# A change to a kernel

A Trainium2 kernel in Tile for eight cores. Each change is traced through the code before it is run; then its result is given, and at the end why.

## The inputs

From the reference program:

~~~python
D_MODEL = 1024
BATCH = 1
SEQ = 128
DEPTH = 1
DEC_BATCH = 1
DEC_SEQ = 1024
PAST_LEN = 128
GRID_W = 64
N_FOURIER_GROUPS = 4
FOURIER_GROUP = D_MODEL // 8
D_FOURIER = N_FOURIER_GROUPS * FOURIER_GROUP
N_HEADS = 8
QK_NOPE = D_MODEL // 16
QK_ROPE = D_MODEL // 32
V_DIM = D_MODEL // 16
Q_RANK = D_MODEL // 4
KV_RANK = D_MODEL // 8
D_ATTN = N_HEADS * V_DIM
ROPE_THETA = 10000.0
EPS = 1e-6
Q_BLOCK = 128
SPLITS = (D_FOURIER, D_FOURIER, Q_RANK, KV_RANK, QK_ROPE, D_ATTN, D_MODEL, D_MODEL)
D_IN = 2 * D_FOURIER + Q_RANK + KV_RANK + QK_ROPE + D_ATTN + 2 * D_MODEL
kernel_name = 'fnet_mla_gated_hybrid_dit_step'
_drawn_inputs = setup_float32
def setup_float32(seed: int = 0) -> dict:
    key = jax.random.key(0)
    ks = jax.random.split(key, 20)
    f32 = jnp.float32
    def nrm(k, shape, scale=1.0):
        return jax.random.normal(k, shape, dtype=f32) * scale
    return {
        'x_prompt': nrm(ks[0], (BATCH, SEQ, D_MODEL)),
        'x_sample': nrm(ks[1], (DEC_BATCH, DEC_SEQ, D_MODEL)),
        'cache_ckv': nrm(ks[2], (DEC_BATCH, DEPTH, PAST_LEN, KV_RANK)),
        'cache_krope': nrm(ks[3], (DEC_BATCH, DEPTH, PAST_LEN, QK_ROPE)),
        'c': nrm(ks[4], (DEC_BATCH, D_MODEL)),
        'c_ctx': nrm(ks[5], (D_MODEL,)),
        'w_ada': nrm(ks[6], (DEPTH, D_MODEL, 3 * D_MODEL), 0.5 * D_MODEL ** -0.5),
        'b_ada': nrm(ks[7], (DEPTH, 3 * D_MODEL), 0.02),
        'w_in': nrm(ks[8], (DEPTH, D_MODEL, D_IN), D_MODEL ** -0.5),
        'q_norm_g': 1.0 + nrm(ks[9], (DEPTH, Q_RANK), 0.02),
        'w_uq': nrm(ks[10], (DEPTH, Q_RANK, N_HEADS * (QK_NOPE + QK_ROPE)), Q_RANK ** -0.5),
        'kv_norm_g': 1.0 + nrm(ks[11], (DEPTH, KV_RANK), 0.02),
        'w_ukv': nrm(ks[12], (DEPTH, KV_RANK, N_HEADS * (QK_NOPE + V_DIM)), KV_RANK ** -0.5),
        'w_f_out': nrm(ks[13], (DEPTH, D_FOURIER, D_MODEL), D_FOURIER ** -0.5),
        'w_a_out': nrm(ks[14], (DEPTH, D_ATTN, D_MODEL), D_ATTN ** -0.5),
        'w_out': nrm(ks[15], (DEPTH, D_MODEL, D_MODEL), D_MODEL ** -0.5),
        'final_norm_g': 1.0 + nrm(ks[16], (D_MODEL,), 0.02),
    }
def setup_float32(seed=0):
    import zlib
    import numpy as np
    out = dict(_drawn_inputs(seed))
    spreads = {}
    factors = {'cache_ckv': 8.0,
     'cache_krope': 8.0,
     'q_norm_g': 8.0,
     'w_uq': 3.951,
     'final_norm_g': 2.857}
    for name, (base, spread) in spreads.items():
        noise = np.random.default_rng([zlib.crc32(name.encode()), seed]).standard_normal(out[name].shape)
        drawn = base * np.exp(spread * noise) if base else spread * noise
        out[name] = __import__('jax').numpy.asarray(drawn.astype(out[name].dtype))
    for name, factor in factors.items():
        out[name] = (out[name] * factor).astype(out[name].dtype)
    return out
def setup_inputs():
    return {k: jnp.asarray(v).astype(jnp.bfloat16) for k, v in setup_float32(0).items()}
~~~

## The kernel

This version passes the check below. Parts that the changes do not touch are left out, as marked.

~~~python
import numpy as np
import concourse.bass as bass
import concourse.tile as tile
from concourse import mybir
from concourse.libnrt import PhysicalAddress
from concourse.kernels.custom_comms.operand import get_peer_info
ALLC = ("core_a", "core_b", "hbm")
G = [list(range(8))]
F32 = mybir.dt.float32
F16 = mybir.dt.float16
BF = mybir.dt.bfloat16
AF = mybir.ActivationFunctionType
ALU = mybir.AluOpType
EPS = 1e-6
QSCALE = 96.0 ** -0.5
def input_shard_spec():
    return {
        "x_prompt": (None, ALLC, None),
        "x_sample": (None, ALLC, None),
        "w_ada": (None, None, ALLC),
        "b_ada": (None, ALLC),
        "w_ukv": (None, None, ("core_a", "core_b")),
    }
def _tables():
    f16 = np.float16
    ident = np.eye(128)
# ... lines 27 to 53 left out
    pr = np.zeros((2, 128, 2, 64), f16)
# ... lines 55 to 74 left out
def _chip(arm):
    base = arm.logical - arm.logical % 8
    cores = [PhysicalAddress(arm.pa.node_id, arm.pa.rid, pnc) for pnc in range(8)]
    return arm.logical % 8, {q.to_logical() - base: q for q in cores}
def kernel(tc, ins, outs):
# ... lines 80 to 84 left out
    V, A, P, T = nc.vector, nc.scalar, nc.gpsimd, nc.tensor
    from contextlib import ExitStack
    with ExitStack() as st:
        sb = st.enter_context(tc.sbuf_pool(name="sb", bufs=1))
# ... lines 89 to 92 left out
        po = st.enter_context(tc.psum_pool(name="po", bufs=1))
        st.enter_context(tc.manual_schedule())
        def mm(dt=F32, n=512):
            return pmm.tile([128, n], dt, name="mm", tag="mm")
        def m2(dt=F32, n=512):
            return psm.tile([128, n], dt, name="m2", tag="ps")
        def pi(ap):
            return ap.rearrange("q (p i) -> q p i", p=2)
        def ip(ap):
            return ap.rearrange("q (i p) -> q p i", p=2)
        modA = sb.tile([128, 8, 6], F32, name="modA")
        ckvA = sb.tile([128, 8, 144], F16, name="ckvA")
        K = [sb.tile([128, 8, 144], F16, name=f"K{a}") for a in range(2)]
        Kc = [sb.tile([128, 128], F16, name=f"Kc{a}") for a in range(2)]
        Qs = sb.tile([128, 2, 8, 64], F16, name="Qs")
        Qp = sb.tile([128, 2, 8, 8], F16, name="Qp")
        uR = sb.tile([128, 8, 144], BF, name="uR")
        XR = sb.tile([128, 8, 144], BF, name="XR")
        H = sb.tile([128, 2, 8, 160], F16, name="H")
        Mr = sb.tile([128, 8, 144], BF, name="Mr")
        yA = [sb.tile([128, 8, 256], BF, name=f"yA{h}") for h in range(4)]
        yP = sb.tile([128, 8, 65], F32, name="yP")
        xpA = sb.tile([16, 8, 128], BF, name="xpA")
        mgpA = sb.tile([128, 8, 8, 16], BF, name="mgpA")
        hT = H[:, 0]
        cc = st.enter_context(tc.collective(replica_groups=G, shared_outs=[xpA[:], modA[:], ckvA[:], K[0][0:96], K[1][0:96], Qs[0:96], Qp[0:96], uR[:], XR[:], H[:, 1], Mr[:], mgpA[:], *[t[:] for t in yA], yP[:]], sems=19))
        S = list(cc.sems)
        def gather(out, in_, pat, a2a=False):
            s = S.pop(0)
            inc = cc.remote_dma_broadcast_einops(out, in_, remote_sem=s, **({"rearrange": pat} if a2a else {"repeat": pat}))
            cc.wait_inc(s, inc, acquire=[out])
        def to_peer(out, in_):
            s = S.pop(0)
            for arm in tc.SwitchCoreId([mybir.EngineType.Pool], n=128):
                r, chip = _chip(arm)
                i = get_peer_info(arm.pa, chip[r ^ 1])
                cc.remote_dma(out, in_, remote_sem=s, pid=i.peer_pid, routing_id=i.peer_routing_id, dma_engine_mask=i.peer_dma_mask)
                cc.wait_inc(s, bin(i.peer_dma_mask).count("1"), acquire=[out])
        def to_root(first, pairs):
            ss_ = [S.pop(0) for _ in range(1 + len(pairs))]
            for arm in tc.SwitchCoreId([mybir.EngineType.Pool], n=128):
                r, chip = _chip(arm)
                i = get_peer_info(arm.pa, chip[0])
                mask = {n: bin(get_peer_info(q, chip[0]).peer_dma_mask).count("1") for n, q in chip.items()}
                for k, (s, (out, in_)) in enumerate(zip(ss_, [first] + pairs)):
                    if r or k == 0:
                        cc.remote_dma(out[:, r, :], in_, remote_sem=s, pid=i.peer_pid, routing_id=i.peer_routing_id, dma_engine_mask=i.peer_dma_mask)
                    if r == 0:
                        cc.wait_inc(s, sum(c for n, c in mask.items() if n or k == 0), acquire=[out])
        hist = []
        def sync_dep(a, b):
            tc.add_manual_dep(a.ins, b.ins.name, mybir.DependencyInfo(mybir.DependencyClass.Sync, mybir.DependencyReason.DATA), reason="pace")
        def load(out, in_, lag=2, after=None):
            d = nc.sync.dma_start(out=out, in_=in_)
            if lag and len(hist) >= lag:
                sync_dep(d, hist[-lag])
            if after is not None:
                sync_dep(d, after)
            hist.append(d)
        winv = ins["w_in"][0].rearrange("(k p) n -> p k n", p=128)
        def wtile(name, n, tag=None):
            return sb.tile([128, 8, n], BF, name=name, tag=tag or name)
        xt = sb.tile([128, 1024], BF, name="xt")
        xp = sb.tile([128, 128], BF, name="xp")
        cs = sb.tile([128, 2, 8], BF, name="cs")
        wada = sb.tile([128, 8, 384], BF, name="wada", tag="wada")
        bada = sb.tile([128, 3], BF, name="bada")
        cst = sb.tile([128, 512], F16, name="cst")
# ... lines 161 to 170 left out
        ident, dftc = cst[:, 0:128], cst[:, 256:512]
        wlr = wtile("wlr", 416)
        load(wlr[:, 0:4, :], winv[:, 0:4, 1024:1440], 0)
        pid = nc.sync.partition_id()
        par = nc.sync.snap(pid % 2)
        onc = sb.tile([128, 2, 128], BF, name="onc")
        wrm = sb.tile([128, 512], BF, name="wrm")
        epsT = sb.tile([128, 1], F32, name="epsT")
        ss = sb.tile([128, 2], F32, name="ss")
        nm = sb.tile([128, 138], F16, name="nm")
        nmv = nm[:, 0:10].rearrange("p (a c) -> p a c", a=2)
        Vt = sb.tile([128, 10, 2, 65], BF, name="Vt")
        V.memset(wrm[:], 1.0)
        V.memset(epsT[:], EPS)
        blk = sb.tile([128, 128], F32, name="blk")
        P.memset(blk[:], 1.0)
        for base, a, b in ((0, -8, 1), (7, 8, -1)):
            P.affine_select(blk[:].rearrange("p (g i) -> p g i", i=8), blk[:].rearrange("p (g i) -> p g i", i=8), pattern=[[a, 16], [0, 8]], compare_op=ALU.is_ge, fill=0.0, base=base, channel_multiplier=b)
        P.memset(H[:, 0, :, 144:160], 0.0)
        P.memset(yP[:], 0.0)
        kr0 = sb.tile([128, 144], F16, name="kr0", tag="kr0")
        onp = sb.tile([128, 2, 64], F16, name="onp")
        c16 = sb.tile([128, 256], F16, name="c16")
        P.memset(kr0[0:96], 0.0)
        P.memset(onp[0:64], 0.0)
        P.memset(c16[:, 160:256], 0.0)
        def warm(n):
            pw_ = po.tile([128, 512], F32, name="pwarm", tag="pr")
            for _ in range(n):
                T.matmul(pw_[:], wrm[:, 0:128], wrm[:], start=True, stop=True)
        warm(8)
        ex = sb.tile([128, 2, 8], F32, name="ex")
        A.activation(ex[:], cs[:], AF.Exp, scale=-1.0)
        V.tensor_scalar(ex[:], ex[:], 1.0, None, ALU.add)
        V.reciprocal(ex[:], ex[:])
        sc16 = sb.tile([128, 8, 2], F16, name="sc16")
        V.tensor_tensor(sc16[:].rearrange("p k c -> p c k"), ex[:], cs[:], ALU.mult)
        V.memset(onc[:, 0], 1.0 / 128)
        V.memset(onc[:, 1], 1.0 / 256)
# ... lines 210 to 212 left out
        def rows(t, v):
            ap = t[96:97] if v else t[96:128]
            if len(ap.shape) > 2:
                ap = ap.rearrange("p r c -> p (r c)") if len(ap.shape) == 3 else ap.rearrange("p a r c -> p (a r c)")
            P.memset(ap.bitcast(F32), one2 if v else 0.0)
# ... lines 218 to 221 left out
        junk = sb.tile([128, 1024], BF, name="junk")
        rs = sb.tile([128, 2], F32, name="rs")
        A.activation(junk[:, 0:128], xp[:], AF.Square, accum_out=ss[:, 1:2])
        A.activation(junk[:], xt[:], AF.Square, accum_out=ss[:, 0:1])
        rsa = A.activation(rs[:, 0:1], ss[:, 0:1], AF.Ln, scale=1.0 / 1024, bias=epsT[:])
        A.activation(rs[:, 0:1], rs[:, 0:1], AF.Exp, scale=-0.5)
        xhp = sb.tile([128, 128], F16, name="xhp")
        pss = pst.tile([128, 512], F32, name="pss", tag="s2")
        T.matmul(pss[:, 0:1], blk[:], ss[:, 1:2], start=True, stop=True)
        A.activation(rs[:, 1:2], pss[:, 0:1], AF.Ln, scale=1.0 / 1024, bias=epsT[:])
        A.activation(rs[:, 1:2], rs[:, 1:2], AF.Exp, scale=-0.5)
        pa = mm()
        for kh in range(2):
# ... lines 235 to 239 left out
        mods = sb.tile([128, 3, 2], F32, name="mods")
        madd = V.tensor_tensor(mods[:], pa[:, 0:6].rearrange("p (i c) -> p i c", c=2), bada[:].unsqueeze(2).broadcast_to([128, 3, 2]), ALU.add)
        gather(modA[:], mods[:].rearrange("p i c -> p (i c)"), "R p f -> S p R f")
        xh = sb.tile([128, 1024], F16, name="xh", tag="xh")
        for h in range(2):
            V.tensor_scalar(xh[:, 512 * h:512 * h + 512], xt[:, 512 * h:512 * h + 512], rs[:, 0:1], None, ALU.mult)
        rs_t = sb.tile([128, 153], F32, name="rs_t")
        load(wlr[:, 4:8, :], winv[:, 4:8, 1024:1440], 0, rsa)
        load(rs_t[:], rs_d[bass.ds(pid, 1)].rearrange("a p c -> (a p) c"), 0)
        rope, sg, sel = rs_t[:, 0:144], rs_t[:, 144:145], rs_t[:, 145:153]
        kg = sb.tile([128, 3], BF, name="kg")
        nc.sync.dma_start(out=kg[:, 0:1], in_=ins["kv_norm_g"][0].rearrange("(k p) -> p k", p=128))
        nc.sync.dma_start(out=kg[:, 1:3], in_=ins["q_norm_g"][0].rearrange("(k p) -> p k", p=128))
        wu = wtile("wu", 512)
        def load_w(t, c0, lag=2, step=None, after=None, hs=(0, 1)):
            for h in hs:
                if step is None:
                    src = winv[:, :, c0 + 256 * h:c0 + 256 * h + 256]
                else:
                    src = winv[:, :, bass.ds(nc.sync.snap(par * step + c0 + 256 * h), 256)]
                load(t[:, :, 256 * h:256 * h + 256], src, lag, after)
        load_w(wu, 0, 0, None, None, (0,))
        wuq = sb.tile([128, 2, 8, 96], BF, name="wuq", tag="wuq")
# ... lines 263 to 265 left out
        tab = sb.tile([128, 2432], F16, name="tab")
# ... lines 267 to 270 left out
        wfa = sb.tile([128, 4, 1024], BF, name="wfa")
        def load_fa(name):
            nc.sync.dma_start(out=wfa[:], in_=ins[name][0].rearrange("(k p) n -> p k n", p=128))
        gB = sb.tile([128, 1024], BF, name="gB", tag="wada")
        wop = sb.tile([128, 8, 128], BF, name="wop", tag="wlr")
        xps = sb.tile([16, 8, 128], BF, name="xps", tag="wuq")
        xpc = sb.tile([128, 128], BF, name="xpc")
        gPo = sb.tile([128, 128], BF, name="gPo")
        wo = sb.tile([128, 8, 1024], BF, name="wo")
        wov = ins["w_out"][0].rearrange("(k p) n -> p k n", p=128)
        pts = []
        for h in range(2):
# ... lines 283 to 285 left out
            for k in range(4):
                d0 = (2 * k + h) * 128
                T.transpose(pv[:, k, :], xh[:, d0:d0 + 128], ident)
        ptp = pst.tile([128, 1024], F16, name="ptp", tag="s2")
        V.tensor_scalar(xhp[:], xp[:], rs[:, 1:2], None, ALU.mult)
        T.transpose(ptp[:, 0:128], xhp[:], ident)
        warm(4)
        mv = modA[:].rearrange("p r (i c) -> p (r i) c", c=2)
        sc1 = sb.tile([128, 8, 2], F32, name="sc1")
        V.tensor_scalar(sc1[:], mv[:, 8:16, :], 1.0, None, ALU.add)
        tpm = sb.tile([128, 8, 16], F32, name="tpm", tag="tpm")
        V.tensor_tensor(tpm[:], ptp[:, 0:128].rearrange("q (t k) -> q k t", k=8), sc1[:, :, 1:2].broadcast_to([128, 8, 16]), ALU.mult)
        V.tensor_tensor(hT[:, :, 128:144].rearrange("q k (p i) -> q k p i", p=2), tpm[:].rearrange("q k (i p) -> q k p i", p=2),
                        mv[:, 0:8, 1:2].unsqueeze(3).broadcast_to([128, 8, 2, 8]), ALU.add)
        for kk in range(8):
            pv = pts[kk % 2][:, kk // 2]
            if kk % 2 == 0:
                hv = V.tensor_scalar(pi(hT[:, kk, 0:128]), ip(pv), sc1[:, kk, 0:1], mv[:, kk, 0:1], ALU.mult, ALU.add)
            else:
                A.activation(pi(hT[:, kk, 0:128]), ip(pv), AF.Identity, scale=sc1[:, kk, 0:1], bias=mv[:, kk, 0:1])
        gBc = sb.tile([128, 8, 128], F16, name="gBc", tag="gBc")
        gRow = sb.tile([128, 1024], F16, name="gRow", tag="xh")
        def g_bc(h):
            P.tensor_scalar(gBc[:, 4 * h:4 * h + 4], mv[:, 16 + 4 * h:20 + 4 * h, 0:1].broadcast_to([128, 4, 128]), 0.5, None, ALU.mult)
        g_bc(0)
        load_w(wz, 512, 0, 928, hv, (0,))
        cch = sb.tile([128, 160], BF, name="cch")
        nc.sync.dma_start(out=cch[:, 0:128], in_=ins["cache_ckv"][0, 0])
        nc.sync.dma_start(out=cch[:, 128:160], in_=ins["cache_krope"][0, 0])
        wukv = sb.tile([128, 2, 128], BF, name="wukv")
        nc.sync.dma_start(out=wukv[:], in_=ins["w_ukv"][0].rearrange("p (a e) -> p a e", a=2))
        nc.sync.dma_start(out=cst[:, 256:512], in_=cst_d[:, 256:512])
        to_peer(H[:, 1], H[:, 0])
        g_bc(1)
        wr = sb.tile([128, 2, 8, 128], BF, name="wr")
        for (d, s) in ((104, 64), (120, 80)):
            P.tensor_copy(wr[:, :, :, d:d + 8], wuq[:, :, :, s:s + 8])
        kgf = sb.tile([128, 3], F32, name="kgf")
        wkv = sb.tile([128, 2, 2, 64], BF, name="wkv")
        wk_ap = wkv[:, 0].rearrange("c a e -> c (a e)")
        wv_ap = wkv[:, 1].rearrange("c a e -> c (a e)")
        cT = sb.tile([128, 128], F16, name="cT")
        pl = m2()
        pk = m2()
        KO = (1, 0, 3, 2, 5, 4, 7, 6)
        for k in KO:
# ... lines 332 to 335 left out
        sq = sb.tile([128, 432], BF, name="sq")
        A.activation(sq[:, 144:432], pl[:, 144:432], AF.Square)
        A.activation(sq[:, 0:144], pl[:, 0:144], AF.Square)
        krs = sb.tile([32, 144], F16, name="krs")
        kt1 = sb.tile([32, 144], F32, name="kt1")
        kt2 = sb.tile([32, 144], F32, name="kt2")
        V.tensor_copy(kr0[96:128], pk[96:128, 0:144])
        V.tensor_copy(kgf[:], kg[:])
        V.tensor_tensor(kt1[:], pk[96:128, 0:144], rope[0:32, :], ALU.mult)
        uS = sb.tile([128, 4, 2, 144], BF, name="uS")
        def u_part(h, pu=None, ts=(0, 1)):
            pu = mm() if pu is None else pu
            for t in ts:
                g = 2 * h + t
                for k in range(8):
                    T.matmul(pu[:, t * 144:(t + 1) * 144], wu[:, k, g * 128:(g + 1) * 128], hT[:, k, 0:144], start=(k == 0), stop=(k == 7))
            return pu
        def u_evac(h, pu):
            A.copy(uS[:, 2 * h:2 * h + 2, 0, :], pu[:, 0:288].rearrange("p (a c) -> p a c", a=2))
        def u_dup(h):
            P.tensor_copy(uS[:, 2 * h:2 * h + 2, 1, :], uS[:, 2 * h:2 * h + 2, 0, :])
        pn = pst.tile([128, 512], F32, name="pn", tag="s2")
        pn2 = m2()
        pr_ = pst.tile([128, 512], F32, name="pr_", tag="s2")
        T.matmul(pn[:, 144:288], onc[:, 1], sq[:, 144:288], start=True, stop=False)
        T.matmul(pn[:, 144:288], onc[:, 1], sq[:, 288:432], start=False, stop=True)
        T.matmul(pn2[:, 0:144], onc[:, 0], sq[:, 0:144], start=True, stop=True)
        pu0 = u_part(0)
        T.matmul(pr_[:, 0:144], cst[:, 128:256], kr0[:], start=True, stop=True)
        pgr = []
        def g_row(h):
            pgr.append(m2())
            for k in range(4):
                T.matmul(pgr[h][:, k * 128:(k + 1) * 128], gBc[:, 4 * h + k, :], ident, start=True, stop=True)
        g_row(0)
        rl = sb.tile([128, 288], F32, name="rl", tag="rl")
        A.activation(rl[:, 144:288], pn[:, 144:288], AF.Ln, bias=epsT[:])
        A.activation(rl[:, 144:288], rl[:, 144:288], AF.Exp, scale=-0.5)
        A.activation(rl[:, 0:144], pn2[:, 0:144], AF.Ln, bias=epsT[:])
        A.activation(rl[:, 0:144], rl[:, 0:144], AF.Exp, scale=-0.5)
        for (d, s) in ((96, 72), (112, 88)):
            A.activation(wr[:, :, :, d:d + 8], wuq[:, :, :, s:s + 8], AF.Copy, scale=-1.0)
        u_evac(0, pu0)
        A.preload_act_table_set("exp_and_others")
        ckvn = sb.tile([128, 144], F16, name="ckvn")
        cqn = sb.tile([128, 2, 144], F16, name="cqn")
        for t in range(2):
            V.scalar_tensor_tensor(cqn[:, t, :], pl[:, 144 * (t + 1):144 * (t + 2)], kgf[:, t + 1:t + 2], rl[:, 144:288], ALU.mult, ALU.mult)
        for h in range(2):
            V.tensor_copy(wr[:, :, 4 * h:4 * h + 4, 0:96], wuq[:, :, 4 * h:4 * h + 4, :])
        kvn = V.scalar_tensor_tensor(ckvn[:], pl[:, 0:144], kgf[:, 0:1], rl[:, 0:144], ALU.mult, ALU.mult)
        V.tensor_tensor(kt2[:], pr_[0:32, 0:144], rope[32:64, :], ALU.mult)
        krl = V.tensor_tensor(krs[:], kt1[:], kt2[:], ALU.add)
        gather(ckvA[:], ckvn[:], "R q c -> S q R c")
        gather(K[0][64:96], krs[:], "R q c -> S q R c")
# ... lines 391 to 393 left out
        qs = sb.tile([96, 8, 2, 64], F16, name="qs")
        qsp = sb.tile([96, 8, 2, 8], F16, name="qsp")
        def sp(ap):
            return ap[:, :, 0:128].rearrange("q a (p i) -> q a p i", p=2)
        def prm(ap):
            return ap[:, :, 128:144].rearrange("q a (p i) -> q a p i", p=2)
        pqs = []
        for j in range(4):
            pq = mm() if j == 0 else (pst.tile([128, 512], F32, name="pq", tag="s2") if j < 3 else m2())
# ... lines 403 to 407 left out
        qts = [sb.tile([128, 2, 144], F16, name=f"qt{j}") for j in range(4)]
        qt2 = [sb.tile([96, 2, 144], F16, name=f"qu{j}") for j in range(4)]
        def q_mult(j):
            V.tensor_tensor(qts[j][64:128], pqs[j][64:128], rope[64:128, :].unsqueeze(1).broadcast_to([64, 2, 144]), ALU.mult)
        qlast = [None]
        def q_rest(j):
            qo = qs[:, 2 * j:2 * j + 2].rearrange("q p a i -> q a p i")
            qpo = qsp[:, 2 * j:2 * j + 2].rearrange("q p a i -> q a p i")
            (A.copy, P.tensor_copy, A.copy, V.tensor_copy)[j](qt2[j][64:96], qts[j][96:128])
            A.activation(qo[0:64], sp(pqs[j][0:64]), AF.Copy, scale=QSCALE)
            A.activation(qpo[0:64], prm(pqs[j][0:64]), AF.Copy, scale=QSCALE)
            qlast[:] = [V.tensor_tensor(qo[64:96], sp(qts[j][64:96]), sp(qt2[j][64:96]), ALU.add)]
            P.tensor_tensor(qpo[64:96], prm(qts[j][64:96]), prm(qt2[j][64:96]), ALU.add)
        q_mult(0)
        for j in range(4):
# ... lines 423 to 434 left out
            load_fa("w_f_out")
        with cmp.Else():
            load_fa("w_a_out")
        for h in range(4):
            load(wo[:, 2 * h:2 * h + 2, :], wov[:, 2 * h:2 * h + 2, :])
        load(wop[:], ins["w_out"][0].rearrange("(k p) (r n) -> r p k n", p=128, r=8)[bass.ds(pid, 1)].rearrange("a p k n -> (a p) k n"))
        load(gPo[:], ins["final_norm_g"].rearrange("(r n) -> r n", r=8)[bass.ds(pid, 1)].broadcast_to([128, 128]))
        load(gB[:], ins["final_norm_g"][:].unsqueeze(0).broadcast_to([128, 1024]))
        gather(Qs[0:96], qs[:], "R q S a i -> S q a R i", a2a=True)
        gather(Qp[0:96], qsp[:], "R q S a i -> S q a R i", a2a=True)
        gPc = sb.tile([128, 8], F32, name="gPc")
        gps = sb.tile([128, 1], F32, name="gps")
        sz = sb.tile([128, 4, 2, 144], BF, name="sz")
        tg = sb.tile([128, 8, 2, 144], F16, name="tg")
        hx = [H[:, :, k, 0:144] for k in range(8)]
        def fillers():
            for g in range(4):
                pz = mm()
                for k in range(8):
                    if k == 4:
                        yield
                    T.matmul(pz[:, 0:288], wz[:, k, g * 128:(g + 1) * 128], hx[k], start=(k == 0), stop=(k == 7))
                tz = wk.tile([128, 288], F32, name="tz")
                A.activation(tz[:], pz[:, 0:288], AF.Tanh, scale=0.5)
                zc = wk.tile([128, 288], BF, name="zc")
                A.copy(zc[:], pz[:, 0:288])
                P.tensor_scalar(tz[:], tz[:], 1.0, None, ALU.add)
                P.tensor_tensor(sz[:, g].rearrange("p o c -> p (o c)"), tz[:], zc[:], ALU.mult)
                yield
            for g in range(8):
                pg = mm()
                for k in range(8):
                    if k == 4:
                        yield
                    T.matmul(pg[:, 0:288], wg[g // 4][:, k, (g % 4) * 128:(g % 4 + 1) * 128], hx[k], start=(k == 0), stop=(k == 7))
                A.activation(tg[:, g].rearrange("p o c -> p (o c)"), pg[:, 0:288], AF.Tanh, scale=0.5)
                yield
        fl = fillers()
        def half(n=1):
            for _ in range(n):
                next(fl, None)
        def fill(n=1):
            half(2 * n)
        ckf = ckvA[:].rearrange("c r i -> c (r i)")
        def k_mm(n):
            pkk = m2() if n else pst.tile([128, 512], F32, name="pkk", tag="s2")
            T.matmul(pkk[:, 0:384], wk_ap, ckf[:, n * 384:(n + 1) * 384], start=True, stop=True)
            return pkk
        def k_ev(n, pkk):
            for a in range(2):
                dst, src = K[a][0:64].rearrange("c r i -> c (r i)")[:, n * 384:(n + 1) * 384], pkk[64 * a:64 * a + 64, 0:384]
                (A.copy if n == 1 else V.tensor_copy)(dst, src)
        fill(1)
        A.copy(gRow[:, 0:512], pgr[0][:])
        A.copy(gRow[:, 512:1024], pgr[1][:])
        half(1)
        pc = po.tile([128, 256], F16, name="pc", tag="pr")
        T.transpose(pc[:, 0:128], c16[:, 0:128], ident)
        T.transpose(pc[:, 128:256], c16[:, 128:256], ident)
        V.tensor_copy(cT[:], pc[:, 0:128])
        V.tensor_copy(wkv[:].rearrange("c t a e -> c a t e"), wukv[:].rearrange("c a (t e) -> c a t e", t=2))
        cp = sb.tile([128, 8, 8, 2], F16, name="cp")
# ... lines 497 to 501 left out
        pkc = pst.tile([128, 512], F32, name="pkc", tag="s2")
# ... lines 503 to 505 left out
        for a in range(2):
            A.copy(Kc[a][64:96, :], pc[0:32, 128:256])
        k_ev(2, k_mm(2))
        fill(1)
        kp = [sb.tile([128, 8, 8, 2], F16, name=f"kp{a}") for a in range(2)]
# ... lines 511 to 513 left out
        for n in range(0, 10, 4):
            pvv = pst.tile([128, 512], F32, name="pvv", tag="s2") if n < 8 else po.tile([128, 512], F32, name="pvv", tag="pr")
            m = min(4, 10 - n)
            for t in range(m):
                T.matmul(pvv[:, t * 128:(t + 1) * 128], vs[n + t], wv_ap, start=True, stop=True)
            A.copy(Vt[:, n:n + m, :, 0:64], pvv[:, 0:m * 128].rearrange("p (t a e) -> p t a e", t=m, a=2))
        Xs = sb.tile([128, 8, 144], BF, name="Xs")
        Xv = Xs[:].rearrange("c (i b) (o t) -> c i b o t", b=2, o=2)
        on = sb.tile([128, 4, 2, 64], F16, name="on")
        QA = [Qs[:, a].rearrange("q r i -> q (r i)") for a in range(2)]
        QP = [Qp[:, a].rearrange("q r i -> q (r i)") for a in range(2)]
        mxs = sb.tile([128, 2, 4, 3], F32, name="mxs")
        KP = [kp[a][:].rearrange("c r i p -> c (r i p)") for a in range(2)]
        UN = [(a, f) for a in range(2) for f in range(2)]
        AX = mybir.AxisListType.X
        def max_step(u, s):
            a, f = UN[u]
            ps = m2()
            if s == 0:
                for t in range(2):
                    q0 = (2 * f + t) * 128
                    T.matmul(ps[:, t * 128:(t + 1) * 128], QA[a][:, q0:q0 + 128], Kc[a][:], start=True, stop=True)
                if f == 0:
                    T.matmul(ps[:, 256:384], Qp[:].rearrange("q a r i -> q (a r i)"), KP[a], start=True, stop=True)
                V.tensor_reduce(mxs[:, a, 2 * f:2 * f + 2, 2:3], ps[:, 0:256].rearrange("p (t k) -> p t k", t=2), AX, ALU.max)
                if f == 0:
                    V.tensor_reduce(nmv[64 * a:64 * a + 64, a, 4:5], ps[64 * a:64 * a + 64, 256:384], AX, ALU.max, negate=True)
            else:
                t, n = 2 * f + (s - 1) // 2, (s - 1) % 2
                T.matmul(ps[:], QA[a][:, t * 128:(t + 1) * 128], K[a][:, 4 * n:4 * n + 4, 0:128], start=True, stop=True)
                V.tensor_reduce(mxs[:, a, t, n:n + 1], ps[:], AX, ALU.max)
                if s == 4:
                    V.tensor_reduce(nmv[:, a, 2 * f:2 * f + 2], mxs[:, a, 2 * f:2 * f + 2, :], AX, ALU.max, negate=True)
        def row(u):
            a, f = UN[u]
            prow = m2(F16, 384) if u == 3 else mm(F16, 384)
            for t in range(2):
                T.transpose(prow[:, t * 128:(t + 1) * 128], nm[:, 5 * a + 2 * f + t:5 * a + 2 * f + t + 128], ident)
            if f == 0:
                T.transpose(prow[:, 256:384], nm[:, 5 * a + 4:5 * a + 132], ident)
            A.copy(QA[a][96:97, 256 * f:256 * f + 256], prow[0:1, 0:256])
            if f == 0:
                A.copy(QP[a][96:97], prow[0:1, 256 + 64 * a:320 + 64 * a])
        pov = [None, None]
        pes = {}
        def s_step(u, s):
            a, f = UN[u]
            if f == 0 and s == 0:
                pov[a] = po.tile([128, 5, 65], F32, name="pov", tag="pr")
            pe = wk.tile([128, 512], BF, name="pe", bufs=4)
            s2 = pst.tile([128, 512], F32, name="s2", tag="s2")
# ... lines 565 to 569 left out
            else:
                n = 256 if f else 320
                T.matmul(s2[:, 0:256], Kc[a][:], q, start=True, stop=True)
                if f == 0:
                    T.matmul(s2[:, 256:320], KP[a], QP[a], start=True, stop=True)
            A.activation(pe[:, 0:n], s2[:, 0:n], AF.Exp)
            pes[u, s] = pe
        def p_v(u, s):
            a, f = UN[u]
            pe = pes.pop((u, s))
            for j in range(2 if s < 4 else 1):
                kt = 2 * s + j
                for t in range(2):
                    T.matmul(pov[a][:, 2 * f + t, :], pe[:, 256 * j + t * 128:256 * j + (t + 1) * 128], Vt[:, kt, a, :], start=(u % 2 == 0 and kt == 0 and t == 0), stop=(kt == 8), skip_group_check=True)
            if s == 4 and f == 0:
                T.matmul(pov[a][:, 4, :], pe[:, 192:320], Vt[:, 9, a, :], start=False, stop=True, skip_group_check=True)
        def norm_o(a):
            rc = wk.tile([128, 5], F32, name="rc")
            p_ = pov[a]
            V.reciprocal(rc[:, 0:4].unsqueeze(2), p_[:, 0:4, 64:65])
            V.reciprocal(rc[64:128, 4:5], p_[64:128, 4, 64:65])
            V.scalar_tensor_tensor(on[:, :, a, :], p_[:, 0:4, 0:64], 0.5, rc[:, 0:4].unsqueeze(2).broadcast_to([128, 4, 64]), ALU.mult, ALU.mult)
            V.tensor_scalar(onp[64:128, a, :], p_[64:128, 4, 0:64], rc[64:128, 4:5], 0.5, ALU.mult, ALU.mult)
        uc = sb.tile([128, 4, 128], F16, name="uc", tag="rl")
        up = sb.tile([128, 8, 8, 2], F16, name="up")
        ucn = sb.tile([128, 2, 128], F16, name="ucn")
        ud = sb.tile([128, 5, 256], F16, name="ud")
        def dft_c(n, m):
            pd = mm()
            for t in range(m):
                o, (e, r) = pd[:, t * 256:(t + 1) * 256], divmod(n + t, 2)
                if e == 2:
                    T.matmul(o, up[:].rearrange("c r i p -> c (r i p)"), dftc, start=True, stop=True)
                else:
                    T.matmul(o, uc[:, r], dftc, start=True, stop=False)
                    T.matmul(o, ucn[:, r] if e else uc[:, 2 + r], dftq, start=False, stop=True)
            V.tensor_copy(ud[:, n:n + m, :], pd[:, 0:m * 256].rearrange("p (t f) -> p t f", t=m))
        wog = sb.tile([128, 8, 1024], BF, name="wog")
        def w_gate(k):
            (P if k in (2, 4, 6) else V).tensor_tensor(wog[:, k, :], wo[:, k, :], gRow[:], ALU.mult)
        scl = 0.5 / float(np.sqrt(1024 * 128.0))
        pfs = []
        def pf_part(cs2):
            if cs2 == 0:
                pfs.append(m2())
            for e in range(2):
                for r in range(2):
                    T.matmul(pfs[0][:, 256 * e:256 * e + 256], ud[:, 2 * e + r, cs2 * 128:(cs2 + 1) * 128], seq[:, cs2, r, e, :], start=(cs2 == 0 and r == 0 and e == 0), stop=(cs2 == 1 and r == 1), skip_group_check=True)
        def pf_out():
            for e in range(2):
                A.activation(Xv[:, :, 0, :, 0:64].rearrange("c i o (t e) -> e c i o t", e=2)[e], pfs[0][:, 256 * e:256 * e + 256].rearrange("c (i o t) -> c i o t", i=4, o=2), AF.Copy, scale=scl)
            pfp = m2()
            for cs2 in range(2):
                T.matmul(pfp[:, 0:64], ud[:, 4, cs2 * 128:(cs2 + 1) * 128], prt[:, cs2, :], start=(cs2 == 0), stop=(cs2 == 1))
            A.activation(Xv[:, :, 0, :, 64:72], pfp[:, 0:64].rearrange("c (i o t) -> c i o t", i=4, o=2), AF.Copy, scale=0.5 / 128.0)
        steps = [(u, s) for u in range(4) for s in range(5)]
        msteps = [(0, s) for s in (1, 2, 0, 3, 4)] + steps[5:]
        LAG, PV = 8, 2
        for i in range(21 + LAG + PV):
# ... lines 629 to 639 left out
                pu1 = u_part(1, None, (0,))
            if i == 4:
                u_evac(1, u_part(1, pu1, (1,)))
                u_dup(1)
            if i == 4:
                gather(uR[:], uS[:].rearrange("c g p i -> c (g p) i"), "R c S i -> S c R i", a2a=True)
                gather(xpA[:], xps[:], "R t S c -> S t R c", a2a=True)
                for r in range(8):
                    load(xpc[16 * r:16 * r + 16, :], xpA[:, r, :], 0)
            if i == 6:
                P.tensor_tensor(gPc[:], mv[:, 16:24, 1], sel, ALU.mult)
                P.tensor_scalar(gPc[:], gPc[:], 0.5, None, ALU.mult)
            if i in (0, 1, 6, 8, 20, 21, 23, 26, 28, 29):
                half()
            if i == 12:
                P.tensor_scalar(uc[:], uR[:, 4:8, 0:128], sg[:, 0:1], None, ALU.mult)
                P.tensor_tensor(uc[:], uc[:], uR[:, 0:4, 0:128], ALU.add)
                P.tensor_scalar(ucn[:], uc[:, 2:4], -1.0, None, ALU.mult)
                P.tensor_copy(up[:], uR[:, :, 128:144].rearrange("c r (p i) -> c r i p", p=2))
            if i == 22:
                V.tensor_reduce(gps[:], gPc[:], AX, ALU.add)
            if 20 < i < 29:
                w_gate(i - 21)
            if i in (12, 17):
                row((i - 7) // 5)
            if 0 <= i - LAG < 20:
                s_step(*steps[i - LAG])
            j = i - LAG - PV - (i > 18)
            if i != 19 and 0 <= j < 20:
                p_v(*steps[j])
                if j == 9:
                    norm_o(0)
        norm_o(1)
        fill(1)
        pA = m2(F16, 640)
        for t in range(4):
            T.transpose(pA[:, t * 128:(t + 1) * 128], on[:, t].rearrange("q a e -> q (a e)"), ident)
        T.transpose(pA[:, 512:640], onp[:].rearrange("q a e -> q (a e)"), ident)
        pAs = pA[:, 0:512].rearrange("c (i o t) -> c i o t", i=4, o=2)
        pAp = pA[:, 576:640].rearrange("c (i o t) -> c i o t", i=4, o=2)
        for o in range(2):
            V.tensor_copy(Xv[:, :, 1, o, 0:64], pAs[:, :, 1 - o, :])
            V.tensor_copy(Xv[:, :, 1, o, 64:72], pAp[:, :, 1 - o, :])
        gather(XR[:], Xs[:], "R c S i -> S c R i", a2a=True)
        fill(100)
        A.preload_act_table_set("natural_log_exp_and_others")
        Xm = sb.tile([128, 4, 2, 144], BF, name="Xm")
        M = sb.tile([128, 2, 8, 144], BF, name="M")
        mg = sb.tile([128, 8, 128], BF, name="mg")
        mgp = sb.tile([128, 8, 16], BF, name="mgp")
        def mg_add(k):
            V.tensor_tensor(mg[:, k:k + 2].rearrange("c k (i p) -> c k p i", p=2), M[:, 0, k:k + 2, 0:128].rearrange("c k (p i) -> c k p i", p=2),
                            Mr[:, k:k + 2, 0:128].rearrange("c k (p i) -> c k p i", p=2), ALU.add)
        def mgp_add(k):
            P.tensor_tensor(mgp[:, k:k + 4], M[:, 0, k:k + 4, 128:144], Mr[:, k:k + 4, 128:144], ALU.add)
        for o in range(2):
            for c0, n, t0 in ((0, 64, 0), (128, 8, 64)):
                V.tensor_tensor(Xm[:, :, o, c0:c0 + 2 * n].rearrange("c g (p i) -> c g p i", p=2),
                                XR[:, :, o * 72 + t0:o * 72 + t0 + n].rearrange("c (g p) i -> c g p i", p=2),
                                sz[:, :, o, c0:c0 + 2 * n].rearrange("c g (p i) -> c g p i", p=2), ALU.mult)
        for n in range(8):
            py = mm() if n % 2 else pst.tile([128, 512], F32, name="py", tag="s2")
            for k in range(4):
                T.matmul(py[:, 0:288], wfa[:, k, n * 128:(n + 1) * 128], Xm[:, k].rearrange("c o t -> c (o t)"), start=(k == 0), stop=(k == 3))
            V.scalar_tensor_tensor(M[:, :, n, :], tg[:, n], 1.0, py[:, 0:288].rearrange("p (o c) -> p o c", o=2), ALU.add, ALU.mult)
            if n % 4 == 3:
                to_peer(Mr[:, n - 3:n + 1], M[:, 1, n - 3:n + 1])
            if n == 6:
                mg_add(0)
        pws = [m2(), m2(), m2()]
        PW = [pws[0][:], pws[1][:, 0:256], pws[2][:, 0:256]]
        WC = ((0, 512), (512, 768), (768, 1024))
        for h in range(3):
            T.matmul(PW[h], ident, xt[:, WC[h][0]:WC[h][1]], start=True, stop=False)
        mgp_add(0)
        mg_add(2)
        mgp_add(4)
        mg_add(4)
        mg_add(6)
        gather(mgpA[:].rearrange("q r k t -> q r (k t)"), mgp[:].rearrange("q k t -> q (k t)"), "R q c -> S q R c")
        s3 = sb.tile([128, 4], F32, name="s3")
        r3 = sb.tile([128, 4], F32, name="r3")
        pp = po.tile([128, 8, 16], F32, name="pp", tag="pr")
        def w_main(kh, h, k0=None, k1=None):
            for k in range(4 * kh if k0 is None else k0, 4 * kh + 4 if k1 is None else k1):
                T.matmul(PW[h], mg[:, k, :], wog[:, k, WC[h][0]:WC[h][1]], start=False, stop=(k == 7))
        ppx = pst.tile([128, 512], F32, name="ppx", tag="s2")
        oT = sb.tile([128, 128], F16, name="oT", tag="kr0")
        zp = sb.tile([128, 65], F32, name="zp", tag="tpm")
        yt = sb.tile([128, 1024], BF, name="yt", tag="gBc")
        ys = [yt[:, 256 * h:256 * h + 256] for h in range(4)]
        for h in range(3):
            w_main(0, h)
        T.matmul(ppx[:, 0:128], ident, xpc[:], start=True, stop=False)
        w_main(1, 0)
        for k in range(8):
            T.matmul(pp[:], wop[:, k, :], mgpA[:, :, k, :], start=(k == 0), stop=(k == 7))
        V.tensor_scalar(oT[:].rearrange("q (r i p) -> q r p i", r=8, p=2), pp[:].rearrange("q r (p i) -> q r p i", p=2), gps[:], None, ALU.mult)
        w_main(1, 1)
        T.matmul(ppx[:, 0:128], oT[:], ident, start=False, stop=True)
        w_main(1, 2)
        A.activation(junk[:, 0:512], PW[0], AF.Square, accum_out=s3[:, 0:1])
        A.activation(junk[:, 768:1024], PW[1], AF.Square, accum_out=s3[:, 2:3])
        V.tensor_scalar(r3[:, 0:1], s3[:, 0:1], 1.0 / 1024, EPS, ALU.mult, ALU.add)
        V.tensor_tensor(zp[:, 0:64].bitcast(BF), ppx[:, 0:128], gPo[:], ALU.mult)
        V.scalar_tensor_tensor(r3[:, 0:1], s3[:, 2:3], 1.0 / 1024, r3[:, 0:1], ALU.mult, ALU.add)
        A.activation(junk[:, 512:640], ppx[:, 0:128], AF.Square, accum_out=zp[:, 64:65])
        A.activation(junk[:, 640:896], PW[2], AF.Square, accum_out=s3[:, 1:2])
        A.activation(r3[:, 1:2], s3[:, 1:2], AF.Ln, scale=1.0 / 1024, bias=r3[:, 0:1])
        A.activation(r3[:, 1:2], r3[:, 1:2], AF.Exp, scale=-0.5)
        pso = mm(F16, 256)
        T.transpose(pso[:, 0:128], cp[:].rearrange("c r i p -> c (r i p)"), ident)
        T.transpose(pso[:, 128:160], kp[0][64:96].rearrange("c r i p -> c (r i p)"), ident[64:96, 64:96])
        sto = sb.tile([128, 160], BF, name="sto")
        V.tensor_copy(sto[:], pso[:, 0:160])
        nc.sync.dma_start(out=outs[2][0, 0], in_=sto[:, 0:128])
        nc.sync.dma_start(out=outs[3][0, 0], in_=sto[:, 128:160])
        for h in range(4):
            src = PW[0][:, 256 * h:256 * h + 256] if h < 2 else PW[h - 1]
            V.scalar_tensor_tensor(ys[h], src, r3[:, 1:2], gB[:, 256 * h:256 * h + 256], ALU.mult, ALU.mult)
        to_root((yP[:], zp[:]), [(yA[0][64 * e:64 * e + 64], ys[0][64 * e:64 * e + 64]) for e in range(2)] + [(yA[h][:], ys[h]) for h in range(1, 4)])
        A.activation(junk[:, 0:8], yP[:, :, 64:65].rearrange("t r o -> t (r o)"), AF.Copy, accum_out=r3[:, 2:3])
        A.activation(r3[:, 3:4], r3[:, 2:3], AF.Ln, scale=1.0 / 1024, bias=epsT[:])
        A.activation(r3[:, 3:4], r3[:, 3:4], AF.Exp, scale=-0.5)
        jv, yv = junk[:].rearrange("t (r d) -> t r d", r=8), yP[:, :, 0:64].bitcast(BF)
        V.tensor_scalar(jv[:, 3:8], yv[:, 3:8], r3[:, 3:4], None, ALU.mult)
        A.activation(jv[:, 0:3], yv[:, 0:3], AF.Copy, scale=r3[:, 3:4])
        o1 = outs[1][0].rearrange("(r t) d -> t r d", r=8)
        with tc.If(pid == 0):
            for h in range(2):
                nc.sync.dma_start(out=o1[:, 0, 512 * h:512 * h + 512], in_=yt[:, 512 * h:512 * h + 512])
            nc.sync.dma_start(out=outs[0][0], in_=junk[:])
            for e in range(2):
                nc.sync.dma_start(out=o1[64 * e:64 * e + 64, 1:8, 0:256], in_=yA[0][64 * e:64 * e + 64, 1:8, :])
            for h in range(1, 4):
                nc.sync.dma_start(out=o1[:, 1:8, 256 * h:256 * h + 256], in_=yA[h][:, 1:8, :])
~~~

## The check

Each version is built for the chip and then run in the instruction-level simulator with its race detector on. The run must end, and the outputs must be finite and agree with the reference within bounds. A version can fail by a data race, a semaphore race, a deadlock, NaN or inf, wrong values, a read of memory that it has not written, or a refusal by the build. The simulator fills memory that was never written with NaN and refuses most reads of bytes that still belong to an earlier tile. Tile gives a tile its slot at its first write; tiles of one tag take their slots in the order in which the code first writes them, while other ready work may be reordered; a deadlock over slots is found when the kernel is built. The race detector takes semaphore waits and drains, with what follows from them, as order. Queue order serves between TensorE's matmuls and transposes, except in the row-tile case below; on another engine it does not order a compute instruction's write after an earlier compute instruction's read, whatever the distance. It also counts as data races, when nothing orders them, two engines on one PSUM bank and 32-partition quadrant, reads included; two matmuls from different row tiles of one tiling mode into one bank and quadrant; and two Pool instructions in which different Q7 cores both read or both write the same 16 partitions, the cores being counted from each operand's start partition. A wait on an engine's compute instruction covers its earlier compute instructions. Most reads of SBUF or PSUM bytes last written under another tensor's name are refused, padding included.

## Change 1, to the kernel above

~~~diff
--- before.py
+++ after.py
@@ -444,6 +444,8 @@
         gather(Qp[0:96], qsp[:], "R q S a i -> S q a R i", a2a=True)
         gPc = sb.tile([128, 8], F32, name="gPc")
         gps = sb.tile([128, 1], F32, name="gps")
+        gPb = sb.tile([128, 128], F16, name="gPb")
+        gPr = sb.tile([128, 128], F16, name="gPr")
         sz = sb.tile([128, 4, 2, 144], BF, name="sz")
         tg = sb.tile([128, 8, 2, 144], F16, name="tg")
         hx = [H[:, :, k, 0:144] for k in range(8)]
@@ -649,6 +651,8 @@
             if i == 6:
                 P.tensor_tensor(gPc[:], mv[:, 16:24, 1], sel, ALU.mult)
                 P.tensor_scalar(gPc[:], gPc[:], 0.5, None, ALU.mult)
+            if i == 11:
+                V.tensor_reduce(gps[:], gPc[:], AX, ALU.add)
             if i in (0, 1, 6, 8, 20, 21, 23, 26, 28, 29):
                 half()
             if i == 12:
@@ -656,8 +660,12 @@
                 P.tensor_tensor(uc[:], uc[:], uR[:, 0:4, 0:128], ALU.add)
                 P.tensor_scalar(ucn[:], uc[:, 2:4], -1.0, None, ALU.mult)
                 P.tensor_copy(up[:], uR[:, :, 128:144].rearrange("c r (p i) -> c r i p", p=2))
-            if i == 22:
-                V.tensor_reduce(gps[:], gPc[:], AX, ALU.add)
+            if i == 12:
+                P.tensor_copy(gPb[:], gps[:].broadcast_to([128, 128]))
+            if i == 25:
+                pgp = m2()
+                T.matmul(pgp[:, 0:128], gPb[:], ident, start=True, stop=True)
+                A.copy(gPr[:], pgp[:, 0:128])
             if 20 < i < 29:
                 w_gate(i - 21)
             if i in (12, 17):
@@ -681,6 +689,7 @@
             V.tensor_copy(Xv[:, :, 1, o, 0:64], pAs[:, :, 1 - o, :])
             V.tensor_copy(Xv[:, :, 1, o, 64:72], pAp[:, :, 1 - o, :])
         gather(XR[:], Xs[:], "R c S i -> S c R i", a2a=True)
+        P.tensor_tensor(wop[:], wop[:], gPr[:].unsqueeze(1).broadcast_to([128, 8, 128]), ALU.mult)
         fill(100)
         A.preload_act_table_set("natural_log_exp_and_others")
         Xm = sb.tile([128, 4, 2, 144], BF, name="Xm")
@@ -691,7 +700,8 @@
             V.tensor_tensor(mg[:, k:k + 2].rearrange("c k (i p) -> c k p i", p=2), M[:, 0, k:k + 2, 0:128].rearrange("c k (p i) -> c k p i", p=2),
                             Mr[:, k:k + 2, 0:128].rearrange("c k (p i) -> c k p i", p=2), ALU.add)
         def mgp_add(k):
-            P.tensor_tensor(mgp[:, k:k + 4], M[:, 0, k:k + 4, 128:144], Mr[:, k:k + 4, 128:144], ALU.add)
+            P.tensor_tensor(mgp[:, k:k + 4].rearrange("c k (i p) -> c k p i", p=2), M[:, 0, k:k + 4, 128:144].rearrange("c k (p i) -> c k p i", p=2),
+                            Mr[:, k:k + 4, 128:144].rearrange("c k (p i) -> c k p i", p=2), ALU.add)
         for o in range(2):
             for c0, n, t0 in ((0, 64, 0), (128, 8, 64)):
                 V.tensor_tensor(Xm[:, :, o, c0:c0 + 2 * n].rearrange("c g (p i) -> c g p i", p=2),
@@ -719,31 +729,30 @@
         gather(mgpA[:].rearrange("q r k t -> q r (k t)"), mgp[:].rearrange("q k t -> q (k t)"), "R q c -> S q R c")
         s3 = sb.tile([128, 4], F32, name="s3")
         r3 = sb.tile([128, 4], F32, name="r3")
-        pp = po.tile([128, 8, 16], F32, name="pp", tag="pr")
         def w_main(kh, h, k0=None, k1=None):
             for k in range(4 * kh if k0 is None else k0, 4 * kh + 4 if k1 is None else k1):
                 T.matmul(PW[h], mg[:, k, :], wog[:, k, WC[h][0]:WC[h][1]], start=False, stop=(k == 7))
         ppx = pst.tile([128, 512], F32, name="ppx", tag="s2")
-        oT = sb.tile([128, 128], F16, name="oT", tag="kr0")
         zp = sb.tile([128, 65], F32, name="zp", tag="tpm")
         yt = sb.tile([128, 1024], BF, name="yt", tag="gBc")
         ys = [yt[:, 256 * h:256 * h + 256] for h in range(4)]
         for h in range(3):
             w_main(0, h)
+        mgpC = sb.tile([128, 8, 128], BF, name="mgpC")
+        for h in range(2):
+            V.tensor_copy(mgpC[:, 4 * h:4 * h + 4].rearrange("q k (r t) -> q k r t", r=8), mgpA[:, :, 4 * h:4 * h + 4, :].rearrange("q r k t -> q k r t"))
         T.matmul(ppx[:, 0:128], ident, xpc[:], start=True, stop=False)
         w_main(1, 0)
+        w_main(1, 1)
         for k in range(8):
-            T.matmul(pp[:], wop[:, k, :], mgpA[:, :, k, :], start=(k == 0), stop=(k == 7))
-        V.tensor_scalar(oT[:].rearrange("q (r i p) -> q r p i", r=8, p=2), pp[:].rearrange("q r (p i) -> q r p i", p=2), gps[:], None, ALU.mult)
-        w_main(1, 1)
-        T.matmul(ppx[:, 0:128], oT[:], ident, start=False, stop=True)
+            T.matmul(ppx[:, 0:128], mgpC[:, k, :], wop[:, k, :], start=False, stop=(k == 7))
         w_main(1, 2)
+        V.tensor_tensor(zp[:, 0:64].bitcast(BF), ppx[:, 0:128], gPo[:], ALU.mult)
         A.activation(junk[:, 0:512], PW[0], AF.Square, accum_out=s3[:, 0:1])
+        A.activation(junk[:, 512:640], ppx[:, 0:128], AF.Square, accum_out=zp[:, 64:65])
         A.activation(junk[:, 768:1024], PW[1], AF.Square, accum_out=s3[:, 2:3])
         V.tensor_scalar(r3[:, 0:1], s3[:, 0:1], 1.0 / 1024, EPS, ALU.mult, ALU.add)
-        V.tensor_tensor(zp[:, 0:64].bitcast(BF), ppx[:, 0:128], gPo[:], ALU.mult)
         V.scalar_tensor_tensor(r3[:, 0:1], s3[:, 2:3], 1.0 / 1024, r3[:, 0:1], ALU.mult, ALU.add)
-        A.activation(junk[:, 512:640], ppx[:, 0:128], AF.Square, accum_out=zp[:, 64:65])
         A.activation(junk[:, 640:896], PW[2], AF.Square, accum_out=s3[:, 1:2])
         A.activation(r3[:, 1:2], s3[:, 1:2], AF.Ln, scale=1.0 / 1024, bias=r3[:, 0:1])
         A.activation(r3[:, 1:2], r3[:, 1:2], AF.Exp, scale=-0.5)
@@ -754,21 +763,24 @@
         V.tensor_copy(sto[:], pso[:, 0:160])
         nc.sync.dma_start(out=outs[2][0, 0], in_=sto[:, 0:128])
         nc.sync.dma_start(out=outs[3][0, 0], in_=sto[:, 128:160])
-        for h in range(4):
+        def ys_out(h):
             src = PW[0][:, 256 * h:256 * h + 256] if h < 2 else PW[h - 1]
             V.scalar_tensor_tensor(ys[h], src, r3[:, 1:2], gB[:, 256 * h:256 * h + 256], ALU.mult, ALU.mult)
+        ys_out(0)
+        r4 = sb.tile([128, 2], F32, name="r4")
         to_root((yP[:], zp[:]), [(yA[0][64 * e:64 * e + 64], ys[0][64 * e:64 * e + 64]) for e in range(2)] + [(yA[h][:], ys[h]) for h in range(1, 4)])
-        A.activation(junk[:, 0:8], yP[:, :, 64:65].rearrange("t r o -> t (r o)"), AF.Copy, accum_out=r3[:, 2:3])
-        A.activation(r3[:, 3:4], r3[:, 2:3], AF.Ln, scale=1.0 / 1024, bias=epsT[:])
-        A.activation(r3[:, 3:4], r3[:, 3:4], AF.Exp, scale=-0.5)
+        V.tensor_reduce(r4[:, 0:1], yP[:, :, 64:65].rearrange("t r o -> t (r o)"), AX, ALU.add)
+        A.activation(r4[:, 1:2], r4[:, 0:1], AF.Ln, scale=1.0 / 1024, bias=epsT[:])
+        A.activation(r4[:, 1:2], r4[:, 1:2], AF.Exp, scale=-0.5)
         jv, yv = junk[:].rearrange("t (r d) -> t r d", r=8), yP[:, :, 0:64].bitcast(BF)
-        V.tensor_scalar(jv[:, 3:8], yv[:, 3:8], r3[:, 3:4], None, ALU.mult)
-        A.activation(jv[:, 0:3], yv[:, 0:3], AF.Copy, scale=r3[:, 3:4])
+        A.activation(jv[:], yv[:], AF.Copy, scale=r4[:, 1:2])
+        for h in range(1, 4):
+            ys_out(h)
         o1 = outs[1][0].rearrange("(r t) d -> t r d", r=8)
         with tc.If(pid == 0):
-            for h in range(2):
-                nc.sync.dma_start(out=o1[:, 0, 512 * h:512 * h + 512], in_=yt[:, 512 * h:512 * h + 512])
+            nc.sync.dma_start(out=o1[:, 0, 0:512], in_=yt[:, 0:512])
             nc.sync.dma_start(out=outs[0][0], in_=junk[:])
+            nc.sync.dma_start(out=o1[:, 0, 512:1024], in_=yt[:, 512:1024])
             for e in range(2):
                 nc.sync.dma_start(out=o1[64 * e:64 * e + 64, 1:8, 0:256], in_=yA[0][64 * e:64 * e + 64, 1:8, :])
             for h in range(1, 4):
~~~

### Trace

1. The diff, hunk by hunk.
 - Hunk 1: new F16 SBUF tiles `gPb` and `gPr`, 128x128, own tags.
 - Hunk 2: `V.tensor_reduce(gps...)` moves from i=22 to i=11.
 - Hunk 3: at i=12 Pool copies `gps` into `gPb`; at i=25 `pgp = m2()` (PSUM tag "ps"), one matmul, `A.copy` into `gPr`.
 - Hunk 4: Pool multiplies `wop` in place by `gPr`.
 - Hunk 5: `mgp_add` writes `mgp` with t permuted from (p i) to (i p).
 - Hunk 6: `pp` (tag "pr") and `oT` (tag "kr0") go; `mgpC` (BF, [128,8,128]) is new; the product with `wop` accumulates into `ppx` directly; the `zp` write and its Square move up.
 - Hunk 7: the `ys` loop becomes `ys_out(h)`; `ys_out(0)` runs before `to_root`, `ys_out(1..3)` after the root normalisation; new tile `r4`; one ACT instruction writes all of `junk`; output DMAs are reordered.

2. `gps` moved to i=11. Is its input complete? `gPc` is written by two Pool instructions at i=6, both traced before i=11, and the reduce reads that same tile. Its reader at i=12 is traced after it. The read-after-write pairs cross engines and Tile emits the semaphores. In trace order the write comes first in each pair, so this closes.

3. `P.tensor_copy(gPb[:], gps[:].broadcast_to([128, 128]))`: SBUF to SBUF on Pool, F32 to F16, no PSUM operand, so it is legal there. Each Q7 core handles its own partitions on both sides.

4. `T.matmul(pgp[:, 0:128], gPb[:], ident, ...)`. The Trainium skill's TensorE page gives lhsT.T @ rhs, so out[m,n] = sum over k of gPb[k,m]*ident[k,n] = gps[n]. Every row of `gPr` therefore carries gps along the free axis. The old code scaled `oT` row q by gps[q], with q the output column, so the column n of `wop` is the right axis. The value agrees.

5. Can `pgp` block the "ps" rotation? Its one writer is the matmul and its one reader is `A.copy`, both placed directly after it. A later `m2()` waits only for that copy. `pfs[0]` may be held across several iterations; the calls to `pf_part` and `pf_out` are in left-out lines, as is the depth of the pool. In the printed lines ACT's copy takes its data only from this matmul, and the matmul reads `gPb`, written at i=12. No printed line forms a cycle.

6. `P.tensor_tensor(wop[:], wop[:], gPr...unsqueeze(1).broadcast_to([128, 8, 128]), ALU.mult)`. `wop` was loaded by `load(wop[:], ...)` before the loop, under its own name, and `gPr` was written at i=25. The write is traced after both and before the matmuls that use `wop`. All SBUF, BF output. Scaling a BF weight in place adds one rounding, small beside the BF rounding already there.

7. The prompt order. `M[:, 0, k, 128:144]` holds t as (p i). The new `mgp` view "c k (i p) -> c k p i" stores position 2i+p, whereas the old code did this when writing `oT` through "q (r i p) -> q r p i". Example: p=1, i=3 is source offset 11 and now lands at 7; formerly `oT` column 16r+7. The same permutation, applied once.

8. `mgpC`: view "q k (r t) -> q k r t" from `mgpA` "q r k t -> q k r t", for h=0 the k values 0..3 and for h=1 the values 4..7. All 8x128 columns are written before the eight matmuls. `T.matmul(ppx[:, 0:128], mgpC[:, k, :], wop[:, k, :], start=False, stop=(k == 7))` yields [(r t), n], the layout of `xpc` (rows 16r+t), which was put there first with `start=True`. The old product transposed through `ident` had that layout too.

9. Could the accumulation in `ppx` lose its bits? The Trainium skill's PSUM page says a first matmul clears bits across its whole bank in the quadrants it writes. Between the `ident, xpc` matmul and k=7 only `w_main(1,0)` and `w_main(1,1)` run, both with `start=False` and into other tiles. Two live tiles do not share a bank. The sum stays intact.

10. `zp` and the Square both read `ppx`, VectorE first and then ScalarE. That is a same-bank pair on two engines. Tile orders same-bank accesses of two engines within one tensor, so the reads do not overlap. `zp[:, 0:64]` and `zp[:, 64:65]` are disjoint columns and both are written before `to_root`.

11. Removing `pp` and `oT` takes away their readers and writers together; the only later use of either name was the `oT` matmul, also removed. Space grows by 256+256+2048+32 bytes per partition; the total cannot be formed from the printed parts.

12. Now the tail, with the order as traced: `ys_out(0)`, `to_root(...)`, the `r4` reduce, Ln, Exp, the `junk` write, then `for h in range(1, 4): ys_out(h)`. `ys_out(0)` writes `ys[0]`, which is `yt[:, 0:256]`. The `to_root` call still lists `[(yA[h][:], ys[h]) for h in range(1, 4)]`. Are `ys[1..3]` written by anything earlier? `yt` is a fresh tile with tag "gBc"; its only writers are the `ys_out` calls, and calls 1..3 come later.

13. Does `to_root` defer its sends? Its body runs `for k, (s, (out, in_)) in enumerate(...)` and calls `cc.remote_dma(out[:, r, :], in_, ...)` at once under `if r or k == 0`. By hand: core 0 (r=0) sends only k=0, `zp`. Core 1 sends k=0 `zp`, k=1 and 2 the two halves of `ys[0]` (written), k=3 `yt[:, 256:512]`, k=4 `yt[:, 512:768]`, k=5 `yt[:, 768:1024]`. Core 7 does the same with r=7. So k=3..5 on cores 1 to 7 read unwritten columns.

14. Could the scheduler place the writes first? Dependencies are tracked in trace order: the send reads and `ys_out(1..3)` writes afterwards, a write-after-read. That edge makes the writes wait for the sends, the reverse of what the data needs. Reordering of ready work cannot cross it.

15. What lies in those bytes? `yt` takes the "gBc" slot at its first write, `ys_out(0)`. The slot is 2048 bytes; columns 256 to 1023, bytes 512 to 2047, were last written by `g_bc` under the name `gBc`. A read of them as `yt` is a read of bytes still belonging to an earlier tile.

16. Remaining places. `r4[:, 0:1]` is reduced from `yP[:, :, 64:65]`, which is zeroed by `P.memset(yP[:], 0.0)` and then delivered on core 0. On core 0 `ys_out(1..3)` finish before the DMA of `yt[:, 512:1024]`, and `ys_out(1)` before that of `yt[:, 0:512]`, so core 0's own rows are sound. Its `yA[1..3]` rows 1..7 are what the bad sends would fill.

17. Weighing. The gate folding, the row permutation and the accumulation all trace as equal to the old arithmetic. The early sends in step 13 occur on seven cores on every schedule, fixed by the write-after-read edge. The first fault to be met should be the refused read of `yt` columns that still hold `gBc`; stale values at the output would only be its consequence if the read were let through. The forecast is a failure by reading unwritten or foreign bytes.

Verdict before the run: it reads memory that it has not written, or goes out of bounds (chance of passing: 4 in 100).

### Result

The version read memory that it had not written, or went out of bounds.

~~~text
concourse.bass_interp.WorkerFailure: Worker process crashed during simulation: 2 (exit code 1), 3 (exit code 1), 4 (exit code 1), 5 (exit code 1), 6 (exit code 1), 7 (exit code 1), 8 (exit code 1)
Worker 2 raised RuntimeError: Attempt to read data for sbuf tensor yt_1916 (id: 146) accessed memory that's potentially conflicting with
- gBc_301 (line 306, id: 66)
(The other workers' errors are in this exception's `raised`, and on stderr.)
~~~

## Trying a fix

Steps 13 to 15 found it: the message's yt_1916 is the `yt` that `to_root` sends, and gBc_301 (line 306) the former owner of its slot. Workers 2 to 8 fit cores 1 to 7. The repair must write `ys[1]` to `ys[3]` before the sends.

~~~diff
--- before.py
+++ after.py
@@ -767,5 +767,6 @@
             src = PW[0][:, 256 * h:256 * h + 256] if h < 2 else PW[h - 1]
             V.scalar_tensor_tensor(ys[h], src, r3[:, 1:2], gB[:, 256 * h:256 * h + 256], ALU.mult, ALU.mult)
-        ys_out(0)
+        for h in range(4):
+            ys_out(h)
         r4 = sb.tile([128, 2], F32, name="r4")
         to_root((yP[:], zp[:]), [(yA[0][64 * e:64 * e + 64], ys[0][64 * e:64 * e + 64]) for e in range(2)] + [(yA[h][:], ys[h]) for h in range(1, 4)])
@@ -775,6 +776,4 @@
         jv, yv = junk[:].rearrange("t (r d) -> t r d", r=8), yP[:, :, 0:64].bitcast(BF)
         A.activation(jv[:], yv[:], AF.Copy, scale=r4[:, 1:2])
-        for h in range(1, 4):
-            ys_out(h)
         o1 = outs[1][0].rearrange("(r t) d -> t r d", r=8)
         with tc.If(pid == 0):
~~~

All four quarters of `yt` are now written before `to_root` is traced, so each send depends on its writer and no byte of `gBc` is read. No tile, semaphore or count is added. What remains is a fault that the crash hid: the extra rounding of `wop` by `gPr`, or an order in the new root tail, where VectorE now forms the sum over `yP[:, :, 64:65]`. The printed lines show neither going wrong, so a pass is likely. Chance of passing: 88 in 100.

The patched version passed the check.

The run confirms that writing all of `yt` before `to_root` cures the fault, with the VectorE sum into `r4` kept; on a chip the patched version was not run. It gives up one part of the change, the late `ys_out(1..3)` behind the root normalisation. Splitting `to_root`, with those three quarters sent after their writes, would be another place to mend; it was not tried.

## Why change 1 failed

The deciding rule comes from the message and the check's text: most reads of bytes that still belong to an earlier tile are refused, and the send's read of `yt` was one of them. Before the change the loop over four `ys` stood above `to_root`, so every sent column was written first. Change 1 left only `ys_out(0)` above the call, while cores 1 to 7 still send all four quarters.

A chip would be harmed, by the code: nothing in the kernel stops the read, and stale `gBc` bytes would go into `o1`. Not run.

The trace in hindsight. The forecast was right. Step 13 decided it, by running `to_root` by hand for cores 0, 1 and 7; step 15 named the earlier tile and the right bytes, 512 to 2047, and step 14 correctly turned away the rescue by reordering.

Step 6 called the added rounding of `wop` small beside the BF rounding already there. It is a rounding to the same type, so it is of like size, and `gPb` also rounds `gps` to F16. The pass shows only that the outputs stay within the bounds.

Step 5 rested on left-out lines, the depth of the pool behind `m2()` and the calls of `pf_part`. The patched version differs from the failing one only in where `ys_out(1..3)` stands, so its pass shows that the folded gate of steps 3 to 8, the accumulation of step 9, the rotation of step 5 and the space of step 11 get through the check together. It also ran the VectorE sum into `r4` of step 16. The late `ys_out(1..3)` on core 0 is not in it, and no completed run of that order is shown.

To carry over. When a write is moved past a send or another reader, list every operand of that reader, including those taken only in the arms of other cores, and check that each one's bytes are written above the call.
